# A change to a kernel

A Trainium2 kernel in raw Bass for eight cores. Each change is traced through the code before it is run; then its result is given, and at the end why.

## The inputs

From the reference program:

~~~python
D_MODEL = 2048
BATCH = 4
SEQ = 4096
DEPTH = 1
N_DIFF_HEADS = 6
HEAD_DIM = 128
V_HEAD_DIM = 2 * HEAD_DIM
ATTN_QK_WIDTH = N_DIFF_HEADS * 2 * HEAD_DIM
ATTN_V_WIDTH = N_DIFF_HEADS * V_HEAD_DIM
LAYER_INDEX = 1
LAMBDA_INIT = 0.8 - 0.6 * math.exp(-0.3 * (LAYER_INDEX - 1))
Q_BLOCK = 128
ROPE_THETA = 500000.0
ROT_DIM = HEAD_DIM // 4
N_FOURIER_GROUPS = 4
FOURIER_GROUP_DIM = 128
FOURIER_WIDTH = N_FOURIER_GROUPS * FOURIER_GROUP_DIM
Q_END = ATTN_QK_WIDTH
K_END = Q_END + ATTN_QK_WIDTH
V_END = K_END + ATTN_V_WIDTH
F_END = V_END + FOURIER_WIDTH
GA_END = F_END + D_MODEL
GF_END = GA_END + D_MODEL
IN_WIDTH = GF_END
D_FF = ((8 * D_MODEL // 3 + 255) // 256) * 256
RMS_EPS = 1e-5
kernel_name = "gated_diffattn_fnet_hybrid_block"
def setup_inputs(seed: int = 0) -> dict:
    key = jax.random.key(seed)
    ks = jax.random.split(key, 16)
    f32 = jnp.float32
    def dense(k, fan_in, fan_out):
        return jax.random.normal(k, (fan_in, fan_out), f32) * fan_in ** -0.5
    return {
        "x": jax.random.normal(ks[0], (BATCH, SEQ, D_MODEL), f32),
        "g_mix": 1.0 + 0.02 * jax.random.normal(ks[1], (D_MODEL,), f32),
        "w_in": dense(ks[2], D_MODEL, IN_WIDTH),
        "lambda_q1": 0.1 * jax.random.normal(ks[3], (HEAD_DIM,), f32),
        "lambda_k1": 0.1 * jax.random.normal(ks[4], (HEAD_DIM,), f32),
        "lambda_q2": 0.1 * jax.random.normal(ks[5], (HEAD_DIM,), f32),
        "lambda_k2": 0.1 * jax.random.normal(ks[6], (HEAD_DIM,), f32),
        "g_subln": 1.0 + 0.02 * jax.random.normal(ks[7], (V_HEAD_DIM,), f32),
        "w_attn_branch": dense(ks[8], ATTN_V_WIDTH, D_MODEL),
        "w_four_branch": dense(ks[9], FOURIER_WIDTH, D_MODEL),
        "w_out": dense(ks[10], D_MODEL, D_MODEL),
        "g_ffn": 1.0 + 0.02 * jax.random.normal(ks[11], (D_MODEL,), f32),
        "w_gate": dense(ks[12], D_MODEL, D_FF),
        "w_up": dense(ks[13], D_MODEL, D_FF),
        "w_down": dense(ks[14], D_FF, D_MODEL),
        "g_final": 1.0 + 0.02 * jax.random.normal(ks[15], (D_MODEL,), f32),
    }
~~~

## The kernel

This version passes the check below. Parts that the changes do not touch are left out, as marked.

~~~python
import contextlib
import math
import numpy as np
import ml_dtypes
import concourse.bass as bass
import concourse.mybir as mybir
from concourse.bass_utils import run_bass_kernel_spmd
F32 = mybir.dt.float32
BF16 = mybir.dt.bfloat16
AF = mybir.ActivationFunctionType
ALU = mybir.AluOpType
AX = mybir.AxisListType
# ... lines 13 to 24 left out
K1 = 1024
# ... lines 26 to 40 left out
    def when(self, *key):
        if self.final:
            return self.sem, self.counts[(self.name, key)]
        return self.sem, 1
# ... lines 45 to 48 left out
class Gate:
# ... lines 50 to 52 left out
    def wait_ge(self, sem, value):
        if self.met.get(sem.name, 0) < value:
            self.met[sem.name] = value
            self.eng.wait_ge(sem, value)
# ... lines 57 to 60 left out
        self.at = lo
# ... lines 62 to 69 left out
def projection_plan():
# ... lines 71 to 73 left out
    def alone(P, ms):
        order.append(('f', P, None))
# ... lines 76 to 89 left out
    order.append(('f', 2, None))
# ... lines 91 to 100 left out
    for x in range(24):
        first.append((0, 17 + x))
        if x < 16:
            first.append((1, x))
    for (lo, hi), steps in ((w1, [(1, s) for s in range(16, 41)]),
# ... lines 106 to 109 left out
        for x, step in enumerate(steps):
            at_slot.setdefault(slots[x * len(slots) // len(steps)], []).append(step)
# ... lines 112 to 117 left out
    def bank(key):
        uses.append(key)
        return len(uses) - 1
    loaded = False
    for i, (kd, P, m) in enumerate(order):
        e = {'kind': kd, 'P': P, 'm': m, 'i': i, 'pre': first if i == 0 else []}
        e['slots'] = [at_slot.get((i, s), []) for s in range(8)]
        if kd == 'f':
            e['w'] = list(range(len(loads), len(loads) + 4))
# ... lines 127 to 131 left out
        elif kd == 'v':
            e['w'] = list(range(len(loads), len(loads) + 4))
# ... lines 134 to 139 left out
            e['out'] = list(range(nout, nout + 4))
# ... lines 141 to 167 left out
        entries.append(e)
# ... lines 169 to 191 left out
def projection_stage(g):
# ... lines 193 to 195 left out
    x_at = {key: n for n, key in enumerate(xs)}
# ... lines 197 to 247 left out
        key = uses[use]
        if key[0] in 'fv':
# ... lines 250 to 274 left out
    def pe(e, w):
        held = []
        def form(steps):
            new = [x for x in steps if x[1] < 16]
            now = held + new[:-1]
            held[:] = new[-1:]
            for P, s in now:
# ... lines 282 to 288 left out
        def prod(u, n, b, first):
# ... lines 290 to 295 left out
            elif n == 4:
# ... lines 297 to 308 left out
        for u in entries:
            P, i = u['P'], u['i']
            form(u['pre'])
            if u['kind'] == 'f':
# ... lines 313 to 326 left out
                continue
            if u['kind'] == 'v':
# ... lines 329 to 348 left out
                continue
# ... lines 350 to 363 left out
    def act(e, w):
        def form(steps):
            for P, s in steps:
                if s == 16:
# ... lines 368 to 370 left out
                    elif P > 0:
# ... lines 372 to 379 left out
                if s >= 16:
                    continue
# ... lines 382 to 384 left out
                else:
                    n = x_at[(P, 's', s)]
# ... lines 387 to 390 left out
                elif P > 0:
                    w.wait_ge(*sq_sum.when(SUMMED_BEFORE[P], s + 14))
                e.activation(out=sqb[s % 2][:], in_=src, func=AF.Square, scale=1.0).then_inc(*squared.mark(P, s))
        def store(u):
            P, i = u['P'], u['i']
            for a in range(2):
# ... lines 397 to 399 left out
                elif u['rope']:
# ... lines 401 to 419 left out
        for u in entries:
            P, i = u['P'], u['i']
            form(u['pre'])
            if u['kind'] == 'f':
# ... lines 424 to 434 left out
                continue
            if u['kind'] == 'v':
# ... lines 437 to 450 left out
                continue
# ... lines 452 to 483 left out
    def dve(e, w):
        def form(steps):
            for P, s in steps:
# ... lines 487 to 490 left out
                if s < 17:
                    continue
                k, part = (s - 17) // 3, (s - 17) % 3
                if P > 0:
                    na, nb = x_at[(P, 'f', k)], x_at[(P, 'f', k + 8)]
# ... lines 496 to 498 left out
                if part == 0:
# ... lines 500 to 510 left out
                    elif P > 0:
# ... lines 512 to 518 left out
                elif part == 1:
# ... lines 520 to 578 left out
        for u in entries:
            P, i = u['P'], u['i']
            form(u['pre'])
            if u['kind'] == 'f':
                form(u['slots'][3])
                continue
            if u['kind'] == 'v':
# ... lines 586 to 591 left out
                continue
# ... lines 593 to 640 left out
    def pool(e, w):
        issued = [0]
        def issue(k):
            for _ in range(k):
# ... lines 645 to 649 left out
                if n >= 6:
# ... lines 651 to 653 left out
                    elif k0 == 'v':
# ... lines 655 to 661 left out
                elif kind == 'v':
# ... lines 663 to 666 left out
    def sp(e, w):
# ... lines 668 to 680 left out
        def form(steps):
            for P, s in steps:
                if s < 16:
                    if P > 0:
                        x_issue(x_at[(P, 's', s)] + 4)
                elif s == 16 and P == 3:
                    w.wait_ge(*r_inv.when(3))
                    e.dma_start(out=g.r_scr, in_=acc[0][0:1, :]).then_inc(*r_out.mark())
                elif s >= 17 and (s - 17) % 3 == 0:
                    if P == 3 and s == 17:
                        w.wait_ge(*formed.when(2, 7, 'b'))
                        w.wait_ge(*r_out.end())
                        e.dma_start(out=acc[0][:], in_=bass.AP(g.r_scr.tensor, 0, [[0, 128], [1, 1024]])).then_inc(*r_in.mark())
                    if P > 0:
                        x_issue(x_at[(P, 'f', (s - 17) // 3)] + 4)
        e.dma_start(out=gm[:], in_=g.g_mix).then_inc(*cst_in.mark(0))
        e.dma_start(out=sg[:], in_=g.sgn).then_inc(*cst_in.mark(1))
        for k in range(16):
            e.dma_start(out=x0[k], in_=g.xT[k, 0]).then_inc(*x0_in[k].mark(k))
        x_issue(4)
        tables_before = None
        for u in entries:
            P, i = u['P'], u['i']
            form(u['pre'])
            if u['kind'] == 'f':
                form(u['slots'][3])
                continue
            if u['kind'] == 'v':
                for t in range(8):
                    form(u['slots'][t])
                if P == 3 and u['m'] == 0:
                    for n in f_outs:
                        w.wait_ge(*stored[n % 4].when(n))
                    w.wait_ge(*formed.end())
                    w.wait_ge(*sq_sum.end())
                    w.wait_ge(*last_product(2))
                    g.attention_preload(e, w)
                continue
            if u['tables']:
                if tables_before is not None:
                    w.wait_ge(*summed.when(tables_before, 'r7'))
                else:
                    w.wait_ge(*formed.when(0, 7, 'b'))
                e.dma_start(out=rpb[:, 0, :], in_=g.rope_c[:, P * 1024:(P + 1) * 1024]).then_inc(*tab_in.mark('c', P, i))
                e.dma_start(out=rpb[:, 1, :], in_=g.rope_s[:, P * 1024:(P + 1) * 1024]).then_inc(*tab_in.mark(P, i))
            if u['rope']:
                tables_before = i
            for s in u['slots']:
                form(s)
    return pe, act, dve, pool, sp
def head_rows(i):
    r = [(2 * (i // 4), (i % 4) * 16, 0, 16), (2 * (i // 4), 64 + (i % 4) * 16, 16, 16)]
    a = i * 96
    got = 0
    while got < 96:
        z, o = (a + got) // 128, (a + got) % 128
        n = min(128 - o, 96 - got)
        r.append((2 * z + 1 if z < 3 else 6 + z - 3, o, 32 + got, n))
        got += n
    return r
def mixing_plan():
    start = {}
    for tb in range(3):
        begin = 32 * (6 * tb + 7) + 29
        for u in range(32):
            t = begin + 6 * u
            if t >= 764:
                t = 768 + 5 * (u - (764 - begin + 5) // 6)
            if t < 796:
                start[tb * 32 + u] = t
    fill = {}
    for n, t in start.items():
        if n % 32 < 16:
            for d, part in ((0, ('a', 0, 6)), (1, ('a', 6, 12)), (3, ('f', 12, 16))):
                fill.setdefault(t + d, []).append((n,) + part)
        else:
            for d, part in ((0, ('o', 0, 6)), (1, ('o', 6, 12)), (2, ('o', 12, 16))):
                fill.setdefault(t + d, []).append((n,) + part)
# ... lines 759 to 765 stand in the diff
            ready = 4 * min(8, (g - 9) // 3 + 1)
            due = 32 if last else max(0, 4 * ((g - 13) // 3 + 1))
            here = []
            while i < 32 and (i < due or (i < ready and load + 2 <= 7)):
                here.append(i)
# ... lines 771 to 799 stand in the diff
    X = [at(f"x{i}", (136 + 4 * i) * K1, [128, 4, 512], BF16) for i in range(2)]
    cdf = at("cdf", 144 * K1, [128, 4, 128], F32)
    cdb = at("cd", 146 * K1, [128, 4, 128], BF16)
# ... lines 803 to 810 stand in the diff
    on = [at(f"on{i}", (64 + 2 * i) * K1, [128, 2, 512], BF16) for i in range(9)]
    yb = at("y", 82 * K1, [128, 4, 512], BF16)
    mT = at("m", 86 * K1, [128, 16, 512], BF16)
    wf = [at(f"w{i}", (102 + 4 * i) * K1, [128, 16, 128], BF16) for i in range(3)]
    gates = [at(f"g{i}", (114 + 2 * i) * K1, [128, 2, 512], BF16) for i in range(2)]
    M1 = at("ma", 118 * K1, [128, 512], F32)
    M2 = at("mb", 120 * K1, [128, 512], F32)
    xr = [at(f"xr{i}", (122 + 2 * i) * K1, [128, 512], F32) for i in range(3)]
    q2b = at("q2", 128 * K1, [128, 512], F32)
    gA = [at(f"ga{i}", (130 + 4 * i) * K1, [128, 4, 512], BF16) for i in range(2)]
    ln = [at(f"ln{i}", (138 + 2 * i) * K1, [128, 512], F32) for i in range(2)]
    rho = at("rho", 142 * K1, [128, 512], BF16)
    oo = at("oo", 144 * K1, [128, 2, 512], F32)
    sq = at("sq", 148 * K1, [128, 2, 512], BF16)
    rstd = at("rstd", 150 * K1, [128, 512], F32)
    rr = at("rr", 196 * K1, [128, 512], F32)
    ones = at("ones", 198 * K1, [128, 128], BF16)
    epsb = at("eps", 198 * K1 + 256, [128, 1], F32)
    lam_s = at("lams", 198 * K1 + 288, [128, 8], F32)
    gsb = at("gs", 198 * K1 + 320, [128, 2], F32)
    gss = at("gss", 198 * K1 + 352, [128, 2], F32)
    g_ffn_s = g.g_ffn_s = at("gffn", CST, [128, 16], F32)
    g_fin_s = g.g_fin_s = at("gfin", CST + 64, [128, 16], F32)
    ones_f = g.ones_f = at("onesf", CST + 256, [128, 128], F32)
    Rb = g.Rb = at("R", CST + 1024, [128, 4, 512], F32)
    eps_s = g.eps_s = epsb
    psc = [g.ps[:, 2 * i:2 * i + 2, :] for i in range(2)]
    pacc = pb[4:6]
    psm = pb[6]
    pab = pb[0:4]
    py = pb[4:6]
    k_in = [dsig(f"k_in{i}") for i in range(6)]
    v_in = [dsig(f"v_in{i}") for i in range(6)]
    q_in = [dsig(f"q_in{i}") for i in range(2)]
    lam_ld = dsig("lam_ld")
    f_in = dsig("f_in")
    cd_in = dsig("cd_in")
    t_in = [[dsig(f"t_in{i}{v}") for v in range(2)] for i in range(2)]
    y_out = dsig("y_out")
    y_in = dsig("y_in")
    conv = dsig("conv")
    wr = g.wr = [nc.alloc_sbuf_tensor_at(f"e_w{i}", [128, 16, 128], BF16, offset=BASE + 152 * K1 + i * 4 * K1) for i in range(6)]
    w_in = g.w_in = [dsig(f"e_w_in{i}") for i in range(6)]
    wf_in = [dsig(f"wf_in{i}") for i in range(3)]
    gate_in = [dsig(f"gate_in{i}") for i in range(2)]
    xr_in = [dsig(f"xr_in{i}") for i in range(3)]
    x2_out = [dsig(f"x2_out{i}") for i in range(3)]
    cst_in = dsig("e_cst_in")
    lam_dve = sig("lam_dve")
    lam_exp = sig("lam_exp")
    scored = sig("scored")
    exped = sig("exped")
    combed = sig("combed")
    valued = sig("valued")
    group = sig("group")
    ones_mm = sig("ones_mm")
    lned = sig("lned")
    ratio = sig("ratio")
    ratio_exp = sig("ratio_exp")
    inv = sig("inv")
    scaled = sig("scaled")
    sqd = sig("sqd")
    ss_mm = sig("ss_mm")
    root = sig("root")
    normed = sig("normed")
    cd_cast = sig("cd_cast")
    pos = sig("pos")
    half = sig("half")
    folded = sig("folded")
    chan = sig("chan")
# ... lines 881 to 889 left out
    g.cst_in, g.valued, g.scored, g.x2_out, g.product_mix = cst_in, valued, scored, x2_out, product
# ... lines 891 to 896 left out
    for t in sorted(fill):
        for (n, kind, k0, k1) in fill[t]:
            if k0 == 0 or kind == 'f':
                seq7.append((n, kind))
    n_mid = len(start)
    g.tail_w = list(range(n_mid, 128))
    tail_keys = [('o', n) for n in range(n_mid, 96)] + [('f', 96), ('f', 97), ('f', 98)]
    for dc in range(16):
        tail_keys.append(('a', 96 + dc))
        if dc < 13:
            tail_keys.append(('f', 99 + dc))
        if dc == 1:
            tail_keys += [('R', 0), ('R', 1)]
    for dc in range(16):
        tail_keys.append(('o', 112 + dc))
        if dc == 3:
            tail_keys.append(('R', 2))
# ... lines 914 to 920 left out
        kind, dc = key
# ... lines 922 to 946 left out
    def pe(e, w):
# ... lines 948 to 970 left out
        def score(s, x):
# ... lines 972 to 977 left out
            elif s > 0:
# ... lines 979 to 983 left out
        def ones_product(s, t):
            w.wait_ge(*group.when(s, t))
            if t == 4 and s >= 2:
                w.wait_ge(*root.when('ln', s - 2))
            elif t == 4:
                w.wait_ge(*lned.when(s, 0))
            elif t == 0 and s > 0:
# ... lines 991 to 1006 left out
        def value(s, i):
            j = i // 4
            piece = 8 * s + j
            w.wait_ge(*combed.when(s, j))
# ... lines 1011 to 1013 left out
            elif i == 0:
                w.wait_ge(*scaled.when(s - 1))
            for d in range(2):
                ins = e.matmul(pacc[d][:], lhsT=vh[piece % 6][:, i % 4, d * 128:(d + 1) * 128], rhs=pg[place[s][j]][:, i % 4, :], start=i == 0, stop=i == 31, skip_group_check=True)
            if i % 4 == 3:
                ins.then_inc(*valued.mark(s, j))
# ... lines 1020 to 1054 left out
        for p in range(25):
            for x in range(32):
# ... lines 1057 to 1067 left out
                for (n, kind, k0, k1) in fill.get(t, []):
# ... lines 1069 to 1074 left out
                    elif kind == 'f':
# ... lines 1076 to 1078 left out
                for s, i in vals.get(t, []):
                    value(s, i)
        for key in tail_keys:
            kind, n = key
            if kind == 'R':
                inv_rms(n)
                continue
# ... lines 1086 to 1091 left out
            elif kind == 'a':
# ... lines 1093 to 1095 left out
    def act(e, w):
# ... lines 1097 to 1107 left out
            for im in range(2):
                w.wait_ge(*chan.when(u, im))
                e.copy(out=y_all[:, 2 * rb + im, q, :], in_=py[im][:]).then_inc(*ycopy.mark(u, im))
        def exponent(s, x):
            n = x // 2
            w.wait_ge(*scored.when(s, x))
            if x % 2 == 0:
                if s == 0 and n == 12:
                    w.wait_ge(*y_out.end())
                rel = before[s][n]
                if rel is not None and rel[0] == 'combed':
                    w.wait_ge(*combed.when(rel[1], rel[2]))
                elif rel is not None:
                    w.wait_ge(*valued.when(rel[1], rel[2]))
            c2 = x % 2 * 2
            e.activation(out=pg[place[s][n]][:, c2:c2 + 2, :], in_=psc[x % 2][:, :, :], func=AF.Exp, scale=scale).then_inc(*exped.mark(s, x))
        def log_sum(s, c):
            w.wait_ge(*ones_mm.when(s, 4 * c + 3))
            if s > 0:
                w.wait_ge(*ratio.when(s - 1, 'rho'))
            e.activation(out=ln[c][:], in_=psm[:], func=AF.Ln, scale=1.0).then_inc(*lned.mark(s, c))
        def ratio_of(s):
            w.wait_ge(*ratio.when(s, 'd'))
            e.activation(out=ln[1][:], in_=ln[1][:], func=AF.Exp, scale=1.0).then_inc(*ratio_exp.mark(s))
        def inverse(s):
            if s > 0:
                w.wait_ge(*scaled.when(s - 1))
            w.wait_ge(*lned.when(s, 0))
            e.activation(out=rr[:], in_=ln[0][:], func=AF.Exp, scale=-1.0).then_inc(*inv.mark(s))
        def rms(s):
            w.wait_ge(*ss_mm.when(s))
            w.wait_ge(*lam_dve.when('eps'))
            if s > 0:
                w.wait_ge(*normed.when(s - 1))
            e.activation(out=rstd[:], in_=psm[:], func=AF.Ln, scale=1.0 / 256.0, bias=epsb[:, 0:1]).then_inc(*root.mark('ln', s))
            w.wait_ge(*root.when('ln', s))
            e.activation(out=rstd[:], in_=rstd[:], func=AF.Exp, scale=-0.5).then_inc(*root.mark('exp', s))
        def square(n):
            tb, _, dc = unit_kind(n)
            m = tb * 16 + dc
            w.wait_ge(*resid.when(n))
            if dc == 0:
                e.activation(out=Rb[:, tb, :], in_=xr[m % 3][:], func=AF.Square, scale=1.0).then_inc(*sq_done.mark(tb, 0, dc))
            else:
                if dc > 1:
                    w.wait_ge(*ssq.when(tb, 0, dc - 1))
                elif tb > 0:
                    w.wait_ge(*ssq.when(tb - 1, 0, 15))
                e.activation(out=q2b[:], in_=xr[m % 3][:], func=AF.Square, scale=1.0).then_inc(*sq_done.mark(tb, 0, dc))
        def inv_rms(tb):
            w.wait_ge(*rs_mm.when(tb, 0))
            e.activation(out=Rb[:, tb, :], in_=pb[tail_bank[('R', tb)]][:], func=AF.Ln, scale=1.0 / D, bias=eps_s[:, 0:1]).then_inc(*rs_act.mark('ln', tb, 0))
            w.wait_ge(*rs_act.when('ln', tb, 0))
            e.activation(out=Rb[:, tb, :], in_=Rb[:, tb, :], func=AF.Exp, scale=-0.5).then_inc(*rs_act.mark('exp', tb, 0))
        for u in range(8):
            halves(u)
            if u > 0:
                outputs(u - 1)
        outputs(7)
        w.wait_ge(*folded.end())
        squares = {start[n] + 4: n for n in start if n % 32 >= 16}
        for p in range(25):
            for x in range(32):
                t = 32 * p + x
                if p < 24:
                    exponent(p, x)
                if p == 0 and x == 16:
                    w.wait_ge(*lam_dve.when('sums'))
                    e.activation(out=lam_s[:, 2:4], in_=lam_s[:, 0:2], func=AF.Exp, scale=1.0).then_inc(*lam_exp.mark())
                if x == 3 and p > 0:
# ... lines 1178 to 1184 stand in the diff
                if x == 24 and p >= 2:
                    rms(p - 2)
                if t in squares:
                    square(squares[t])
        for key in tail_keys:
            kind, n = key
            if key == ('a', 96):
                rms(23)
            if kind == 'R':
                inv_rms(n)
            elif kind == 'o':
                square(n)
    def dve(e, w):
        for s in g.stage_a_done + g.stage_a_stored:
            w.wait_ge(*s.end())
        def fold(u):
            for v in range(2):
                n = u * 4 + v * 2
                w.wait_ge(*pos.when(u, v, 0))
                w.wait_ge(*half.when(u, v))
                if u >= 2:
                    w.wait_ge(*chan.when(u - 2, 1))
                e.tensor_tensor(out=X[u % 2][:, v, :], in0=pab[n % 4][:], in1=a2[u % 2][:, v, :], op=ALU.add)
                e.tensor_tensor(out=X[u % 2][:, 2 + v, :], in0=pab[n % 4][:], in1=a2[u % 2][:, v, :], op=ALU.subtract).then_inc(*folded.mark(u, v))
        def tree(s, t):
            lo, hi = pg[place[s][2 * t]], pg[place[s][2 * t + 1]]
            w.wait_ge(*exped.when(s, 4 * t + 3))
            old = 8 * s + t - 2
            if old >= 0:
                w.wait_ge(*ones_mm.when(old // 8, old % 8))
            if not summed_once(s, t):
                e.tensor_tensor(out=gA[t % 2][:], in0=lo[:], in1=hi[:], op=ALU.add).then_inc(*group.mark(s, t))
                return
            e.tensor_tensor(out=gA[t % 2][:], in0=lo[:], in1=hi[:], op=ALU.add).then_inc(*group.mark(s, t, 'half'))
            w.wait_ge(*group.when(s, t, 'half'))
            e.tensor_tensor(out=gA[t % 2][:, 0:2, :], in0=gA[t % 2][:, 0:2, :], in1=gA[t % 2][:, 2:4, :], op=ALU.add).then_inc(*group.mark(s, t))
        def ratio_log(s):
            w.wait_ge(*lned.when(s, 1))
            e.tensor_tensor(out=ln[1][:], in0=ln[0][:], in1=ln[1][:], op=ALU.subtract).then_inc(*ratio.mark(s, 'd'))
        def ratio_scale(s):
            w.wait_ge(*ratio_exp.when(s))
            w.wait_ge(*lam_dve.when('lam'))
            e.tensor_scalar(out=rho[:], in0=ln[1][:], scalar1=lam_s[:, 5:6], scalar2=None, op0=ALU.mult).then_inc(*ratio.mark(s, 'rho'))
        def combine_maps(s, j):
            one, two = pg[place[s][j]], pg[place[s][8 + j]]
            w.wait_ge(*ratio.when(s, 'rho'))
            e.tensor_tensor(out=two[:], in0=two[:], in1=rho[:].unsqueeze(1).broadcast_to([128, 4, 512]), op=ALU.mult).then_inc(*combed.mark(s, j, 'scaled'))
            w.wait_ge(*combed.when(s, j, 'scaled'))
            e.tensor_tensor(out=one[:], in0=one[:], in1=two[:], op=ALU.add).then_inc(*combed.mark(s, j))
        def rescale(s):
            w.wait_ge(*inv.when(s))
            w.wait_ge(*valued.when(s, 7))
            if s > 0:
                w.wait_ge(*sqd.when(s - 1))
                w.wait_ge(*normed.when(s - 1))
            for j in range(2):
                ins = e.tensor_tensor(out=oo[:, j, :], in0=pacc[j][:], in1=rr[:], op=ALU.mult)
            ins.then_inc(*scaled.mark(s))
        def normalise(s):
            tb, h = s // 6, s % 6
            w.wait_ge(*root.when('exp', s))
            w.wait_ge(*scaled.when(s))
            if s >= 9:
                w.wait_ge(*product.when('a', (s - 9) // 6 * 32 + 15))
            for j in range(2):
                ins = e.scalar_tensor_tensor(out=on[s % 9][:, j, :], in0=oo[:, j, :], scalar=gss[:, j:j + 1], in1=rstd[:], op0=ALU.mult, op1=ALU.mult)
            ins.then_inc(*normed.mark(s))
        def gate_attn(n, bank):
            tb, _, dc = unit_kind(n)
            c = tb * 16 + dc
            w.wait_ge(*gate_in[c % 2].when(c))
            w.wait_ge(*product.when('a', n))
            if c > 0:
                w.wait_ge(*merged.when('m', n - 1 if dc else n - 17))
            e.tensor_tensor(out=M1[:], in0=bank[:], in1=gates[c % 2][:, 0, :], op=ALU.mult).then_inc(*merged.mark('a', n))
        def gate_four(n, bank):
            tb, _, dc = unit_kind(n)
            c = tb * 16 + dc
            w.wait_ge(*gate_in[c % 2].when(c))
            w.wait_ge(*product.when('f', n))
            e.tensor_tensor(out=M2[:], in0=bank[:], in1=gates[c % 2][:, 1, :], op=ALU.mult).then_inc(*merged.mark('f', n))
            w.wait_ge(*merged.when('f', n))
# ... lines 1267 to 1272 stand in the diff
            m = tb * 16 + dc
            w.wait_ge(*product.when('o', n))
            w.wait_ge(*xr_in[m % 3].when(m))
            e.tensor_tensor(out=xr[m % 3][:], in0=bank[:], in1=xr[m % 3][:], op=ALU.add).then_inc(*resid.mark(n))
        def square_sum(n):
            tb, _, dc = unit_kind(n)
            if dc == 0:
                return
            w.wait_ge(*sq_done.when(tb, 0, dc))
            if dc > 1:
                w.wait_ge(*ssq.when(tb, 0, dc - 1))
            e.tensor_tensor(out=Rb[:, tb, :], in0=Rb[:, tb, :], in1=q2b[:], op=ALU.add).then_inc(*ssq.mark(tb, 0, dc))
        e.memset(ones[:], 1.0).then_inc(*lam_dve.mark('ones'))
        e.memset(epsb[:], EPS).then_inc(*lam_dve.mark('eps'))
        e.memset(ones_f[:], 1.0).then_inc(*cst_set.mark(0))
        w.wait_ge(*cd_in.end())
        e.tensor_copy(out=cdb[:], in_=cdf[:]).then_inc(*cd_cast.mark())
        for u in range(8):
            fold(u)
        w.wait_ge(*lam_ld.end())
        e.tensor_tensor(out=lam_w[:, 0, :], in0=lam_in[:, 0, :], in1=lam_in[:, 1, :], op=ALU.mult).then_inc(*lam_dve.mark('m0'))
        e.tensor_tensor(out=lam_w[:, 1, :], in0=lam_in[:, 2, :], in1=lam_in[:, 3, :], op=ALU.mult).then_inc(*lam_dve.mark('m1'))
        w.wait_ge(*lam_dve.when('m1'))
        e.reduce_sum(out=lam_s[:, 0:1], in_=lam_w[:, 0, :], axis=AX.X).then_inc(*lam_dve.mark('s0'))
        e.reduce_sum(out=lam_s[:, 1:2], in_=lam_w[:, 1, :], axis=AX.X).then_inc(*lam_dve.mark('sums'))
        e.tensor_scalar(out=gss[:], in0=gsb[:], scalar1=1.0 - LAMBDA_INIT, scalar2=None, op0=ALU.mult).then_inc(*lam_dve.mark('gss'))
        w.wait_ge(*lam_dve.when('gss'))
        w.wait_ge(*chan.end())
        w.wait_ge(*cst_in.end())
        first, second, outs, sums = {}, {}, {}, {}
        for n, t in start.items():
            if n % 32 < 16:
                first[t + 2], second[t + 4] = n, n
            else:
                outs[t + 3], sums[t + 5] = n, n
        for p in range(25):
            for x in range(32):
                t = 32 * p + x
                if t in sums:
                    square_sum(sums[t])
                if t in first:
                    gate_attn(first[t], pb[7])
                if t in second:
                    gate_four(second[t], pb[7])
                if t in outs:
                    residual(outs[t], pb[7])
                if p == 0 and x == 20:
                    w.wait_ge(*lam_exp.when())
                    e.tensor_tensor(out=lam_s[:, 4:5], in0=lam_s[:, 3:4], in1=lam_s[:, 2:3], op=ALU.subtract).then_inc(*lam_dve.mark('d'))
                    w.wait_ge(*lam_dve.when('d'))
# ... lines 1323 to 1329 stand in the diff
                if x == 4 and p > 0:
                    ratio_scale(p - 1)
                if x >= 4 and x % 3 == 1 and x <= 25 and p > 0:
                    combine_maps(p - 1, (x - 4) // 3)
                if x >= 5 and x % 4 == 1 and p < 24:
                    tree(p, x // 4 - 1)
                if x == 27 and p >= 2:
                    normalise(p - 2)
        for n in range(n_mid, 96):
            residual(n, pb[tail_bank[('o', n)]])
            square_sum(n)
        rescale(23)
        normalise(23)
        for dc in range(16):
            gate_attn(96 + dc, pb[tail_bank[('a', 96 + dc)]])
            gate_four(96 + dc, pb[tail_bank[('f', 96 + dc)]])
            if dc in (5, 8, 11, 14):
                g.h_form(e, w, 0, dc // 3 - 1)
        for dc in range(16):
            residual(112 + dc, pb[tail_bank[('o', 112 + dc)]])
            square_sum(112 + dc)
            if dc in (2, 5, 8, 11):
                g.h_form(e, w, 0, 4 + dc // 3)
    def load_tail(e, w, i):
        if i >= 6:
            old = n_mid + i - 6
            if old % 32 < 16:
                w.wait_ge(*product.when('f', old))
            w.wait_ge(*product.when('o' if old % 32 >= 16 else 'a', old))
        e.dma_start(out=wr[i % 6][:], in_=g.w_scr[(n_mid + i) % 32]).then_inc(*w_in[i % 6].mark(i))
    g.load_tail = load_tail
    def tail_read(n):
        return product.when('o' if n % 32 >= 16 else 'a', n)
    g.tail_read = tail_read
    def pool(e, w):
        def squares(s):
            w.wait_ge(*scaled.when(s))
            if s > 0:
                w.wait_ge(*ss_mm.when(s - 1))
            for j in range(2):
                ins = e.tensor_tensor(out=sq[:, j, :], in0=oo[:, j, :], in1=oo[:, j, :], op=ALU.mult)
            ins.then_inc(*sqd.mark(s))
        for p in range(26):
            if p < 7:
                w.wait_ge(*scored.when(p, 0))
                for i in range(max(0, 5 * p - 3), 5 * p + 2):
                    e.dma_start(out=g.w_scr[i], in_=g.w_af[i] if i < 16 else g.w_o[i - 16]).then_inc(*conv.mark(i))
            if p == 24:
                w.wait_ge(*scored.end())
                for i in range(4):
                    load_tail(e, w, i)
            if p >= 2:
                squares(p - 2)
            if p == 24:
                w.wait_ge(*valued.end())
                load_tail(e, w, 4)
                load_tail(e, w, 5)
    def load_table(e, rb, v):
        src = g.dft_c if v == 0 else g.dft_s
        for k0 in range(0, 16, 8):
            e.dma_start(out=tab[rb][v][:, k0:k0 + 8, :], in_=src[k0 * 128:k0 * 128 + 1024, rb * 512:(rb + 1) * 512].rearrange("(k p) n -> p k n", p=128)).then_inc(*t_in[rb][v].mark(k0))
    def preload(e, w):
        for c0 in range(0, 16, 8):
            e.dma_start(out=fsb[:, c0:c0 + 8, :], in_=g.f_scr[c0 * 128:(c0 + 8) * 128, :].rearrange("(c p) n -> p c n", p=128)).then_inc(*f_in.mark(c0))
        load_table(e, 0, 0)
        load_table(e, 0, 1)
        load_table(e, 1, 0)
    g.attention_preload = preload
    def sp(e, w):
        for s in g.stage_a_done + g.stage_a_stored:
            w.wait_ge(*s.end())
        def load_k(y):
            s, p = y // 8, y % 8
            h, qb = steps[s]
            if y >= 6:
                old = y - 6
                w.wait_ge(*scored.when(old // 8, old % 8 * 4 + 3))
            col = p % 4 * 1024
            for (m, o, p0, n) in head_rows(2 * h + p // 4):
                e.dma_start(out=kT[y % 6][p0:p0 + n, :], in_=g.k_scr[m, o:o + n, col:col + 1024]).then_inc(*k_in[y % 6].mark(y))
        def load_v(y):
            s, j = y // 8, y % 8
            h, qb = steps[s]
            if y >= 6:
                old = y - 6
                w.wait_ge(*valued.when(old // 8, old % 8))
            e.dma_start(out=vh[y % 6][:], in_=g.v_scr[h, :, 4 * j:4 * j + 4, :]).then_inc(*v_in[y % 6].mark(y))
        def load_q(s):
            h, qb = steps[s]
            if s >= 2:
                w.wait_ge(*scored.when(s - 2, 31))
            for c in range(2):
                for (m, o, p0, n) in head_rows(2 * h + c):
                    e.dma_start(out=qh[s % 2][p0:p0 + n, c, :], in_=g.q_scr[m, o:o + n, qb * 512:(qb + 1) * 512]).then_inc(*q_in[s % 2].mark(s))
        def load_w(n):
            if n >= 3:
                old = n - 3
# ... lines 1427 to 1432 stand in the diff
            tb, dc = c // 16, c % 16
            if c >= 2:
                w.wait_ge(*merged.when('f', (c - 2) // 16 * 32 + (c - 2) % 16))
            e.dma_start(out=gates[c % 2][:, 0, :], in_=g.ga_scr[tb, :, dc, :]).then_inc(*gate_in[c % 2].mark(c))
            e.dma_start(out=gates[c % 2][:, 1, :], in_=g.gf_scr[tb, :, dc, :]).then_inc(*gate_in[c % 2].mark(c))
        def load_x(m):
            tb, dc = m // 16, m % 16
            if m >= 3:
                w.wait_ge(*x2_out[m % 3].when(m - 3))
                old = m - 3
                w.wait_ge(*sq_done.when(old // 16, 0, old % 16))
            e.dma_start(out=xr[m % 3][:], in_=g.xT[dc, tb // 2, :, tb % 2 * 512:tb % 2 * 512 + 512]).then_inc(*xr_in[m % 3].mark(m))
        def store_x2(m):
            tb, dc = m // 16, m % 16
            w.wait_ge(*resid.when(tb * 32 + 16 + dc))
            e.dma_start(out=g.x2_scr[dc, tb], in_=xr[m % 3][:]).then_inc(*x2_out[m % 3].mark(m))
        def load_y(tb):
            if tb > 0:
                w.wait_ge(*product.when('f', tb * 32 - 17))
            e.dma_start(out=yb[:], in_=g.y_scr[tb]).then_inc(*y_in.mark(tb))
        e.dma_start(out=cdf[:], in_=g.dft_cd).then_inc(*cd_in.mark())
        load_table(e, 1, 1)
        load_q(0)
        for y in range(5):
            load_k(y)
        e.dma_start(out=lam_in[:].rearrange("p a b -> p (a b)"), in_=bass.AP(g.lams.tensor, 0, [[0, 128], [1, 512]])).then_inc(*lam_ld.mark(0))
        e.dma_start(out=gsb[:], in_=g.g_sub).then_inc(*lam_ld.mark(1))
        e.dma_start(out=g_ffn_s[:], in_=g.g_ffn).then_inc(*cst_in.mark(0))
        e.dma_start(out=g_fin_s[:], in_=g.g_final).then_inc(*cst_in.mark(1))
        w.wait_ge(*pos.end())
        for y in range(6):
# ... lines 1464 to 1470 stand in the diff
            if af:
                g_at.setdefault(t - 7, []).append(tb * 16 + dc)
                if dc == 0:
                    y_at[t - 5] = tb
            else:
                x_at.setdefault(t - 7, []).append(tb * 16 + dc)
                s_at.setdefault(t + 5, []).append(tb * 16 + dc)
        for p in range(25):
            for x in range(32):
# ... lines 1480 to 1489 stand in the diff
                    load_w(n)
                if t in y_at:
                    load_y(y_at[t])
                for c in g_at.get(t, []):
                    load_gates(c)
                for m in s_at.get(t, []):
                    store_x2(m)
                for m in x_at.get(t, []):
                    load_x(m)
        for m in range(n_mid - 48, n_mid - 45):
            load_x(m)
        for m in range(n_mid - 48, 48):
            store_x2(m)
            load_x(m + 3)
        load_y(3)
        load_gates(48)
        load_gates(49)
        for dc in range(16):
            if dc < 14:
                load_gates(50 + dc)
            if dc in (4, 7, 10, 13):
                g.h_load(e, w, 0, dc // 3 - 1)
        for dc in range(16):
            store_x2(48 + dc)
            if dc < 13:
                load_x(51 + dc)
            if dc in (1, 4, 7, 10):
                g.h_load(e, w, 0, 4 + dc // 3)
    return pe, act, dve, pool, sp
def channel_stage(g):
    nc, sig, dsig, pb = g.nc, g.sig, g.dsig, g.pb
    def at(name, off, shape, dt):
        return nc.alloc_sbuf_tensor_at("e_" + name, shape, dt, offset=BASE + off)
    g_ffn_s, g_fin_s, eps_s, ones_f, Rb = g.g_ffn_s, g.g_fin_s, g.eps_s, g.ones_f, g.Rb
    htmp = at("ht", 188 * K1, [128, 2, 512], BF16)
    h_ops = at("h", 0, [128, 7, 8, 512], BF16)
    hx = [at(f"hx{i}", 56 * K1 + i * 2 * K1, [128, 512], F32) for i in range(4)]
    Xb = [at(f"X{i}", 56 * K1 + i * 2 * K1, [128, 512], F32) for i in range(2)]
    Yb = [at(f"Y{i}", 60 * K1 + i * 2 * K1, [128, 512], F32) for i in range(2)]
    Zb = [at(f"Z{i}", 190 * K1 + i * 2 * K1, [128, 512], F32) for i in range(2)]
    vb = [at(f"v{i}", 190 * K1 + i * 2 * K1, [128, 512], F32) for i in range(2)]
    q3b = [at(f"q3{i}", 194 * K1 + i * 2 * K1, [128, 512], F32) for i in range(2)]
    fb = [at(f"fin{i}", 194 * K1 + i * 2 * K1, [128, 512], F32) for i in range(2)]
    wc = [at(f"c{i}", 176 * K1 + i * 2 * K1, [128, 8, 128], BF16) for i in range(7)]
    aT = at("a", 64 * K1, [128, 44, 1024], BF16)
    x3T = at("x3", 0, [128, 16, 1024], F32)
    w_in, wr = g.w_in, g.wr
    hx_in = [dsig(f"hx_in{i}") for i in range(4)]
    v_in = [dsig(f"e_v_in{i}") for i in range(2)]
    x3_out = [dsig(f"x3_out{i}") for i in range(2)]
    fin_in = [dsig(f"fin_in{i}") for i in range(2)]
    fin_out = [dsig(f"fin_out{i}") for i in range(2)]
    last_out = dsig("last_out")
    product = sig("e_product")
    sq_done, ssq, rs_mm, rs_act, x2_out = g.sq_done, g.ssq, g.rs_mm, g.rs_act, g.x2_out
    formed = sig("e_formed")
    combined = sig("e_combined")
    summed = sig("e_summed")
    copied = sig("e_copied")
    silu = sig("silu")
    down = sig("down")
    final = sig("final")
    uses = {}
    frees = []
    def plan_use(key, signal, event):
        uses[key] = len(frees)
        frees.append((signal, event))
    for hf in range(2):
        for ff in range(44):
# ... lines 1559 to 1564 left out
        for dc in range(16):
# ... lines 1566 to 1571 left out
    def bank_free(key):
        if uses[key] < 8:
            return g.tail_release([k for k in g.tail_keys if g.tail_bank[k] == uses[key]][-1])
        signal, event = frees[uses[key] - 8]
        return signal.when(*event)
    wq = []
    wat = {}
    def plan_w(key, src, kn):
        wat[key] = len(wq)
        wq.append((src, kn, key))
# ... lines 1582 to 1587 left out
        for dc in range(16):
# ... lines 1589 to 1600 left out
    def pe(e, w):
# ... lines 1602 to 1605 left out
        def prod(hf, ff, n, b, first):
# ... lines 1607 to 1610 left out
            elif n == 4:
# ... lines 1612 to 1648 left out
    def act(e, w):
# ... lines 1650 to 1654 left out
        for hf in range(2):
# ... lines 1656 to 1670 left out
            for dc in range(16):
                for j in range(2):
# ... lines 1673 to 1677 left out
                    else:
                        if dc > 1:
                            w.wait_ge(*ssq.when(tb, 1, dc - 1))
                        elif hf == 1:
# ... lines 1682 to 1787 left out
    def pool(e, w):
        for n, (src, kn, key) in enumerate(wq):
            if n < 6:
                continue
            elif n < len(g.tail_w):
                g.load_tail(e, w, n)
                continue
            else:
                old = wq[n - 6][2]
                if old[0] == 'x':
                    w.wait_ge(*g.tail_read(old[1]))
                elif old[0] == 'd':
                    w.wait_ge(*product.when('d', old[1], old[2], 1))
                else:
                    w.wait_ge(*combined.when(comb_no(old[1], old[2], 6)))
                    w.wait_ge(*product.when(old[1], old[2], 3 if old[0] == 'g' else 4))
            e.dma_start(out=wr[n % 6][:, 0:kn, :], in_=src).then_inc(*w_in[n % 6].mark(n))
    def h_load(e, w, p, k):
        for kk in (k, k + 8):
            for j in range(2):
# ... lines 1808 to 1811 left out
                elif p == 0:
                    w.wait_ge(*g.valued.end())
# ... lines 1814 to 1817 left out
    def sp(e, w):
        for hf in range(2):
# ... lines 1820 to 1830 left out
            for dc in range(16):
                for j in range(2):
# ... lines 1833 to 1835 left out
                    elif hf == 0:
# ... lines 1837 to 1858 left out
def program(counts, final):
# ... lines 1860 to 1897 left out
    with contextlib.ExitStack() as st:
        g.ps = st.enter_context(nc.psum_tensor("ps", [128, 8, 512], F32))
        g.pb = [g.ps[:, i, :] for i in range(8)]
        g.sig = lambda name: Signal(st.enter_context(nc.semaphore("s_" + name)), name, 1, counts, final)
# ... lines 1902 to 1937 left out
def host_tables(e):
# ... lines 1939 to 1943 left out
    flip = np.where((np.arange(S_FULL) // 512) % 2 == 1, sg, 1.0).astype(np.float32)
# ... lines 1945 to 1972 left out
def make_in_maps(x, g_mix, w_in, lambda_q1, lambda_k1, lambda_q2, lambda_k2, g_subln,
# ... lines 1974 to 1993 left out
    for c in range(8):
# ... lines 1995 to 1999 left out
        in_maps.append(m)
    return in_maps
_NC_CACHE = {}
def kernel(**inputs):
# ... lines 2004 to 2007 left out
    res = run_bass_kernel_spmd(nc, in_maps, core_ids=list(range(8)))
# ... lines 2009 to 2013 left out
~~~

## The check

Each version is built for the chip and then run in the instruction-level simulator with its race detector on. The run must end, and the outputs must be finite and agree with the reference within bounds. A version can fail by a data race, a semaphore race, a deadlock, NaN or inf, wrong values, a read of memory that it has not written, or a refusal by the build. The simulator fills memory that was never written with NaN and refuses most reads of bytes that still belong to an earlier tile.

## Change 1, to the kernel above

~~~diff
--- before.py
+++ after.py
@@ -759,7 +759,11 @@
     vals = {}
     for s in range(24):
         i = 0
-        for g in range(9, 35):
+        if s < 5:
+            for i in range(32):
+                vals.setdefault(32 * (s + 1) + 13 + min(i, 29), []).append((s, i))
+            continue
+        for g in range(9 if s > 5 else 13, 35):
             t = 32 * (s + 1) + g
             last = g == (34 if s < 23 else 31)
             load = 2 + sum(k1 - k0 for (_, _, k0, k1) in fill.get(t, []))
@@ -771,29 +775,32 @@
                 i += 1
                 load += 2
             vals.setdefault(t, []).extend((s, x) for x in here)
-    place = [list(range(16))]
-    spare = [16, 17, 18, 19]
-    before = [[None] * 16]
-    freed = [None] * 4
-    turn = [('combed', 0), ('combed', 1), ('valued', 0)]
-    for j in range(2, 7):
-        turn += [('combed', j), ('valued', j - 1)]
-    for s in range(1, 24):
-        old = place[-1]
-        where = lambda x: old[x[1] + (8 if x[0] == 'combed' else 0)]
-        now = spare + [where(x) for x in turn[:12]]
-        rel = freed + [(x[0], s - 1, x[1]) for x in turn[:12]]
-        left = [('valued', 5), ('combed', 7), ('valued', 6), ('valued', 7)]
-        spare = [where(x) for x in left]
-        freed = [(x[0], s - 1, x[1]) for x in left]
-        place.append(now)
-        before.append(rel)
-    return start, fill, vals, place, before
+    done = {}
+    for t in sorted(vals):
+        for x, i in vals[t]:
+            if i % 4 == 3:
+                done[(x, i // 4)] = t
+    pool = [(-1, n, None) for n in range(27)]
+    place, before = [], []
+    for s in range(24):
+        if s == 6:
+            pool = [entry for entry in pool if entry[1] < 20]
+        place.append([])
+        before.append([])
+        for n in range(16):
+            pool.sort(key=lambda entry: entry[:2])
+            at, group, event = pool.pop(0)
+            place[s].append(group)
+            before[s].append(event)
+        for j in range(8):
+            pool.append((32 * (s + 1) + 6 + 3 * j, place[s][8 + j], ('combed', s, j)))
+            pool.append((done[(s, j)] + 1, place[s][j], ('valued', s, j)))
+    return start, fill, vals, place, before, done
 def mixing_stage(g):
     nc, sig, dsig, pb = g.nc, g.sig, g.dsig, g.pb
     def at(name, off, shape, dt):
         return nc.alloc_sbuf_tensor_at("c_" + name, shape, dt, offset=BASE + off)
-    start, fill, vals, place, before = mixing_plan()
+    start, fill, vals, place, before, done = mixing_plan()
     fsb = at("f", 0, [128, 16, 512], BF16)
     tab = [[at(f"t{i}{v}", (16, 32, 170, 112)[2 * i + v] * K1, [128, 16, 512], BF16) for v in range(2)] for i in range(2)]
     a2 = [at(f"a{i}", (128 + 4 * i) * K1, [128, 2, 512], F32) for i in range(2)]
@@ -803,8 +810,8 @@
     lam_in = at("lam", 147 * K1, [128, 4, 128], F32)
     lam_w = at("lamw", 149 * K1, [128, 2, 128], F32)
     y_all = at("y_all", 48 * K1, [128, 4, 4, 512], BF16)
-    p_at = [4 * i for i in range(16)] + [168, 172, 188, 192]
-    pg = [at(f"p{i}", p_at[i] * K1, [128, 4, 512], BF16) for i in range(20)]
+    p_at = [4 * i for i in range(16)] + [168, 172, 188, 192] + [86 + 4 * i for i in range(7)]
+    pg = [at(f"p{i}", p_at[i] * K1, [128, 4, 512], BF16) for i in range(27)]
     kT = [at(f"k{i}", (152 + 2 * i) * K1, [128, 1024], BF16) for i in range(6)]
     qh = [at(f"q{i}", (164 + 2 * i) * K1, [128, 2, 512], BF16) for i in range(2)]
     vh = [at(f"v{i}", (176 + 2 * i) * K1, [128, 4, 256], BF16) for i in range(6)]
@@ -1178,7 +1185,7 @@
                     log_sum(p - 1, 1)
                 if x == 4 and p > 0:
                     ratio_of(p - 1)
-                if x == 6 and p > 0:
+                if x == (14 if p < 8 else 6) and p > 0:
                     inverse(p - 1)
                 if x == 22 and p < 24:
                     log_sum(p, 0)
@@ -1267,6 +1274,8 @@
             w.wait_ge(*merged.when('a', n))
             if tb > 0:
                 w.wait_ge(*product.when('o', tb * 32 - 1))
+            elif dc == 0:
+                w.wait_ge(*valued.when(5, 7))
             e.tensor_tensor(out=mT[:, dc, :], in0=M1[:], in1=M2[:], op=ALU.add).then_inc(*merged.mark('m', n))
         def residual(n, bank):
             tb, _, dc = unit_kind(n)
@@ -1323,7 +1332,7 @@
                     e.tensor_scalar(out=lam_s[:, 5:6], in0=lam_s[:, 4:5], scalar1=-LAMBDA_INIT, scalar2=None, op0=ALU.add).then_inc(*lam_dve.mark('lam'))
                 if x == 0 and p > 0:
                     tree(p - 1, 7)
-                if x == 2 and p >= 2:
+                if x == (11 if p < 7 else 6 if p == 7 else 2) and p >= 2:
                     rescale(p - 2)
                 if x == 3 and p > 0:
                     ratio_log(p - 1)
@@ -1427,6 +1436,8 @@
                 w.wait_ge(*product.when('o' if old % 32 >= 16 else 'a', old))
                 if old % 32 < 16:
                     w.wait_ge(*product.when('f', old))
+            else:
+                w.wait_ge(*valued.when(5, 7))
             w.wait_ge(*conv.end())
             e.dma_start(out=wf[n % 3][:], in_=g.w_scr[n % 32]).then_inc(*wf_in[n % 3].mark(n))
         def load_gates(c):
@@ -1464,7 +1475,9 @@
             load_v(y)
         w.wait_ge(*ycopy.end())
         e.dma_start(out=g.y_scr.rearrange("t p q n -> p t q n"), in_=y_all[:]).then_inc(*y_out.mark())
-        w_at, g_at, y_at, x_at, s_at = {}, {}, {}, {}, {}
+        w_at, g_at, y_at, x_at, s_at, v_at = {}, {}, {}, {}, {}, {}
+        for y in range(6, 192):
+            v_at.setdefault(done[((y - 6) // 8, (y - 6) % 8)] + 1, []).append(y)
         for n, t in start.items():
             tb, af, dc = unit_kind(n)
             w_at.setdefault(t - 14, []).append(n)
@@ -1480,10 +1493,8 @@
                 t = 32 * p + x
                 if x % 4 == 1 and 8 * p + x // 4 + 5 < 192:
                     load_k(8 * p + x // 4 + 5)
-                if x >= 13 and x % 3 == 1 and p > 0 and 8 * p + (x - 13) // 3 - 2 < 192:
-                    load_v(8 * p + (x - 13) // 3 - 2)
-                if x == 2 and p > 1 and 8 * p - 3 < 192:
-                    load_v(8 * p - 3)
+                for y in v_at.get(t, []):
+                    load_v(y)
                 if x == 2 and p + 1 < 24:
                     load_q(p + 1)
                 for n in w_at.get(t, []):
~~~

### Trace

1. The diff, hunk by hunk.
- `mixing_plan`: values of s<5 get fixed slots; s=5 starts at g=13.
- `place`/`before` now come from a time-sorted pool of 27 groups, cut to groups below 20 at s=6; `done` is returned.
- `pg` grows to 27; groups 20..26 sit at 86K to 114K.
- `inverse` moves to x=14 for p<8.
- `gate_four` and `load_w` gain `valued.when(5, 7)`.
- `rescale` moves to x=11 (p<7) and x=6 (p=7).
- `load_v` is issued from `v_at`, at `done`+1.

2. Values of s<5. i=0..29 fall at 32(s+1)+13+i, and 30 and 31 at 32(s+1)+42, which is 32(s+2)+10. `combine_maps(s, j)` runs on VectorE at x=4+3j, and piece j begins at x=13+4j, so `combed` is earlier. `rescale(s)` at p=s+2, x=11 follows the last value at x=10. `value(s+1, 0)` at x=13 waits `scaled(s)`. For s=4 the end is t=202 and `rescale(4)` is t=203. The accumulator banks are handed over in that order.

3. s=5, by hand. No fill exists before t=253, so load starts at 2 and two values fit per slot. At g=13, due=4 gives four. Then 4,5 at g=14; 6,7 at 15; 8,9 at 16; 10,11 at 17; 12,13 at 18; 14,15 at 19; 16..19 at 21 and 22; 20..23 at 24 and 25; 24..27 at 27 and 28; 28..31 at 30 and 31. `done(5, j)` is 205, 207, 209, 211, 214, 217, 220, 223. `rescale(5)` is t=230, and `value(6, 0)` starts at t=233. Closed.

4. Can `inverse` and `rescale` wait on each other? `inverse(p-1)` at x=14 waits `scaled(p-2)`, set at x=11 (x=6 for p=7). `rescale(p-2)` waits `inv(p-2)`, from the previous p. At p=8, `inverse(7)` at x=6 follows `rescale(6)` at x=2. `ln[0]` is rewritten by `log_sum(p, 0)` at x=22, behind its wait on `ones_mm` (p, 3), which follows `exped` (p, 15), issued on ScalarE after `inverse`. `squares(p-2)` follows `scaled`. The PE line that forms `ss_mm` is left out, but `ones_product` at t=4 waits `root.when('ln', s - 2)` while `rms` comes at x=24, after `log_sum(p, 0)` on the same `psm`. The sum of squares therefore lies between them, well after x=11.

5. Pool, s=0 and s=1. place[0] is 0..15, so `n == 12` still meets group 12 and the `y_out` wait still guards 48K..64K. place[1] is 16..26, 8, 9, 10, 11, 0; labels 38, 41, 44, 47, 49 belong to n=11..15, whose exponents run at t=54..62. Eleven entries remain, and the pattern repeats shifted by 32 through s=5 with wide slack.

6. The cut at s=6 removes seven groups. Could that leave an exponent waiting for a value that PE reaches only after the blocked scores? The groups settle it.
- place[2]: 12,1,13,14,2,15,3,4 / 5,24,6,25,7,26,8,16.
- place[3]: 9,10,17,11,18,0,19,20 / 21,5,22,24,23,6,25,12.
- place[4]: 7,1,26,8,13,16,14,2 / 15,21,3,5,4,22,24,9.
- place[5]: 23,6,10,25,17,12,11,18 / 0,15,19,21,20,3,5,7.

Before the cut the pool holds 11 entries left from s=4 and 16 from s=5. Without groups 20..26 the labels in order are 178, 181, 187, 189, 193, 197, 198, 201, 201, 203, 204, 208, 210, 213, 215, 216, then 218, 219, 221, 224. The exponents run at 192, 194, ..., 222. The closest is four slots early (n=2 is 187 against 196, n=13 is 213 against 218, n=14 is 215 against 220), so every release precedes its use.

7. s=7 onward. The four left (218, 219, 221, 224) meet t=224..230. Then c0=230 at 232, c1=233 at 234, v0=235 at 236, c2=236 at 238. This is the removed `turn` order. With fill, `due` bounds piece j at g=13+3j. Sorting never raises the running maximum of labels above that of the removed order, so, counting the waits before it on the ScalarE queue, no exponent is held for a later event than it was there. Closed.

8. Events. `before` entries are `('combed', s, j)` or `('valued', s, j)`, the form that `exponent` reads as `rel[0]`, `rel[1]`, `rel[2]`. Maps 0..7 of a step are last read by `value`, maps 8..15 by `combine_maps`; the entries match.

9. First writes of groups 20..26, whose event is None. Group 26 spans 110K..114K, and `tab[1][1]` begins at 112K. Is that table still being read? ScalarE waits `folded.end()` before any exponent; each `fold` waits `pos` and `half`, which end the table products. VectorE passed the stage A waits before folding. `X` (136K) and `a2` (128K) lie outside. Closed by `w.wait_ge(*folded.end())`.

10. Handover of 86K..114K. `mT` covers groups 20..23 and `wf` groups 24..26. Last uses: 22, 24 and 26 in s=4; 20, 21, 23 and 25 in s=5. Groups 20 and 21 are `two` maps, read before `combed(5, 4)` and `combed(5, 3)`, which `value` awaits; 23 and 25 are read by `value` itself. `valued(5, 7)` closes at t=223, and the TensorE page says matmuls complete in program order. The first `load_w` is issued at 253-14=239, its first three loads each wait it, and later loads follow on SP. `mT` is first written at t=257 with the wait at dc=0; later dc follow on VectorE. `gates` at 114K and `yb` at 82K..86K do not overlap.

11. `load_v`. Piece y reuses slot y%6 and is issued at `done(y-6)`+1, waiting `valued` of y-6. `done` grows with (s, j): 202 to 205, 223 to 234 at the seams. The last, y=191, follows piece 185 (s=23, j=1), below t=800. The first six pieces are loaded beforehand, so each of the 192 is loaded once and in order, and each slot's count stays in sequence. In `load_v` SP then waits only on PE events one slot older, and K and Q loads keep their lead, so the V loads form no cycle.

12. `conv.end()`: Pool's last conversions come at p=6, after `squares(3)`, whose `scaled(3)` is t=171. SP waits it at t=239. No cycle. Copies are [128,4,512] BF16, the same 4 KiB tile that the operands already take.

13. Nothing found fails. The riskiest new access is the reuse of 86K..114K by `wf` and `mT`, closed by `w.wait_ge(*valued.when(5, 7))` in both places. The slot cut at s=6 is closed by the labels in step 6. Some PE lines are left out, which leaves a little doubt. The forecast is a pass.

Verdict before the run: it passes the check (chance of passing: 88 in 100).

### Result

The version passed the check.

## Why change 1 passed

A near version deadlocked:

~~~text
DeadlockException: Deadlock detected!
simulate(): machine quiescent with 5 timeline(s) still parked — deadlock:
  Core 0: PE waits for ACT, ACT waits for PE.
  Core 0: PE is stuck at I-8594 (EventSemaphore, just before kernel.py:989): s_exped (Sem190) is 194 and must be >= 195. ACT I-26174 (Activation, kernel.py:1130) would add 1, but comes 1 instruction after I-26173, where ACT is stuck; 573 more instructions would add to it.
  Core 0: ACT is stuck at I-26173 (EventSemaphore, just before kernel.py:1130): s_valued (Sem192) is 37 and must be >= 38. PE I-8598 (Matmult, kernel.py:1024) would add 1, but comes 4 instructions after I-8594, where PE is stuck; 154 more instructions would add to it.
[cut]
~~~

From that version to this one:

~~~diff
--- before.py
+++ after.py
@@ -784,5 +784,5 @@
     place, before = [], []
     for s in range(24):
-        if s == 5:
+        if s == 6:
             pool = [entry for entry in pool if entry[1] < 20]
         place.append([])
@@ -1276,5 +1276,5 @@
                 w.wait_ge(*product.when('o', tb * 32 - 1))
             elif dc == 0:
-                w.wait_ge(*valued.when(4, 7))
+                w.wait_ge(*valued.when(5, 7))
             e.tensor_tensor(out=mT[:, dc, :], in0=M1[:], in1=M2[:], op=ALU.add).then_inc(*merged.mark('m', n))
         def residual(n, bank):
@@ -1438,5 +1438,5 @@
                     w.wait_ge(*product.when('f', old))
             else:
-                w.wait_ge(*valued.when(4, 7))
+                w.wait_ge(*valued.when(5, 7))
             w.wait_ge(*conv.end())
             e.dma_start(out=wf[n % 3][:], in_=g.w_scr[n % 32]).then_inc(*wf_in[n % 3].mark(n))
~~~

The easiest place to break is the moment when the pool shrinks from 27 groups to 20. An exponent must not need a group whose release the TensorE queue reaches only after a score that waits for that exponent. The line `if s == 6:` keeps this right.

With the cut at s=5, recounting the printed pool, step 5 consumes the early releases. Four old entries stay, labelled 193, 197, 201 and 203. Step 6 takes 193 for n=0 and 197, `valued(4, 5)`, for n=1.

The message matches. `s_exped` 194 is 6·32+2, so ScalarE is at (6, 2), n=1. `s_valued` 38 is 4·8+6, so it waits for `valued(4, 5)`. That needs value i=23 of s=4, planned at t = 160+13+23 = 196. TensorE is parked on `s_exped` 195, likely the score of t=196, whose wait is left out, and the message puts the matmul four instructions later. Each queue waits for the other.

Cutting at s=6 leaves n=1 the label 181, against its exponent at 194. The smallest margin in step 6 is five. The rule comes from the code's queue order and the message.

On a chip. No chip run of this version is shown, and a pass in the simulator leaves that open.

The trace in hindsight. The forecast was right. Step 6 decided it: it asked the question on which the near version fails, and its list of sixteen labels recounts correctly.

Its summary is false: "The closest is four slots early (n=2 is 187 against 196". The closest is five, at n=5 (197 against 202), n=7, n=13 and n=14, and n=2 is nine early.

Step 4 placed the sum-of-squares product by inference from left-out PE lines. Step 6 also relied on a score wait that is left out. The pass settles in the simulator that neither stops the run.

To carry over. When a buffer pool shrinks part-way through a software pipeline, sort the release times after the cut and compare each with the slot that takes it. A release that a queue reaches only after its own wait for the stage that needs that release is a deadlock.
